# A change to a kernel

A Trainium2 kernel in raw Bass. Each change is traced through the code before it is run; then its result is given, and at the end why.

## The inputs

From the reference program:

~~~python
D_MODEL = 1024
BATCH = 1
SEQ = 256
DEPTH = 1
ROPE_THETA = 500000.0
EPS = 1e-6
Q_BLOCK = 128
A_HEADS = 8
A_KV_HEADS = 2
A_HEAD_DIM = 64
A_ROT_DIM = A_HEAD_DIM // 4
IDX_HEADS = 8
IDX_DIM = 64
IDX_ROT_DIM = IDX_DIM // 4
INDEX_TOPK_MAX = 256
B_HEADS = 8
B_Q_RANK = 256
B_KV_RANK = 128
B_NOPE_DIM = 64
B_ROPE_DIM = 32
B_V_DIM = 64
D_FF = 2816
CONV_WIDTH = 3
A_Q_W = A_HEADS * A_HEAD_DIM
A_KV_W = A_KV_HEADS * A_HEAD_DIM
IDX_Q_W = IDX_HEADS * IDX_DIM
B_OUT_W = B_HEADS * B_V_DIM
IN_SPLITS = [A_Q_W, A_KV_W, A_KV_W, IDX_Q_W, IDX_DIM, IDX_HEADS,
             B_Q_RANK, B_KV_RANK, B_ROPE_DIM, D_MODEL, D_MODEL]
IN_PROJ_W = int(sum(IN_SPLITS))
IN_OFFSETS = [int(o) for o in np.cumsum(IN_SPLITS)[:-1]]
DEPTH_2 = 2
N_MIXERS = 2
N_A_LAYERS = (DEPTH_2 + 1) // 2
N_B_LAYERS = DEPTH_2 // 2
HGRN_EXPAND = 128
HGRN_HEADS = D_MODEL // HGRN_EXPAND
HGRN_FDIM = HGRN_HEADS * HGRN_EXPAND
HGRN_IDIM = D_MODEL // HGRN_HEADS
HGRN_CHUNK = 64
ATTN_HEADS = 8
def setup_inputs(seed=0):
    out = dict(first_inputs(seed))
    for name, value in second_inputs(seed + 1).items():
        if name != "x":
            out[name + "_2"] = value
    return out
def setup_inputs(seed=0):
    import zlib
    import numpy as np
    out = dict(_drawn_inputs(seed))
    spreads = {}
    factors = {'idx_k_norm_g': 3.418,
     'q_a_norm_g': 8.0,
     'kv_a_norm_g': 8.0,
     'norm_ffn_g': 3.147,
     'conv_b': 5.811,
     'norm_mix_2': 3.91,
     'norm_ffn_2': 3.038,
     'hgrn_lb_logits_2': 6.549,
     'hgrn_out_norm_2': 4.887,
     'final_norm_2': 2.829}
    for name, (base, spread) in spreads.items():
        noise = np.random.default_rng([zlib.crc32(name.encode()), seed]).standard_normal(out[name].shape)
        drawn = base * np.exp(spread * noise) if base else spread * noise
        out[name] = __import__('jax').numpy.asarray(drawn.astype(out[name].dtype))
    for name, factor in factors.items():
        out[name] = (out[name] * factor).astype(out[name].dtype)
    return out
~~~

## The kernel

This version passes the check below. Parts that the changes do not touch are left out, as marked.

~~~python
import math
from contextlib import ExitStack
import concourse.bass as bass
import numpy as np
from concourse import mybir
F32 = mybir.dt.float32
F32R = mybir.dt.float32r
I32 = mybir.dt.int32
ALU = mybir.AluOpType
ACT = mybir.ActivationFunctionType
AX_X = mybir.AxisListType.X
P = 128
S = 256
TT = S // P
# ... lines 15 to 18 left out
HEADS = 8
# ... lines 20 to 26 left out
BIAS_LEN = 384
# ... lines 28 to 36 left out
FAR = 1.0e30
UNSEEN = 2.0 ** 100
# ... lines 39 to 44 stand in the diff
    c = np.zeros((P, K_END), np.float32)
    c[:, K_ID:K_ID + P] = np.eye(P)
    dist = S - 1 - np.arange(BIAS_LEN)
# ... lines 48 to 51 left out
    for j in range(BIAS_LEN):
# ... lines 53 to 134 left out
def build(nc, a, out):
    granules, G = plan_granules()
    RING = 3
    GW = 2048
    QK = (2, 3, 4, 5, 6, 7, 8, 9)
    ahead2 = {16: (8,), 17: (9,), 18: (10,), 19: (11,), 20: (12,), 21: (13, 14), 22: (15,)}
    with ExitStack() as ctx:
        def sb(name, shape, dt=F32):
            return ctx.enter_context(nc.sbuf_tensor(name, shape, dt))
        raw = sb("raw", [P, RING, GW])
        w_hi = sb("w_hi", [P, RING, GW], F32R)
        w_lo = sb("w_lo", [P, RING, GW], F32R)
        x_both = sb("x_both", [P, DC, 2, S], F32R)
        x_hi, x_lo = x_both[:, :, 0, :], x_both[:, :, 1, :]
# ... lines 149 to 154 left out
        vcol = sb("vcol", [P, 3, 88])
        stat = sb("stat", [P, 196])
        ident_r = sb("ident_r", [P, P], F32R)
        unseen = sb("unseen", [P, 2, TT, S], F32R)
# ... lines 159 to 165 stand in the diff
            v = work[0:parts, start:start + n]
            names = "abcd"[:len(dims)]
# ... lines 168 to 172 left out
        qi_T = region(7632, HEADS, S, parts=HD)
        qb_T = region(7632, HEADS, S, parts=BQ)
        qa_T = region(9680, HEADS, S, parts=HD)
        kb_T = region(11728, HEADS, S, parts=BQ)
# ... lines 177 to 180 left out
        v_b = region(16592, TT, 512)
# ... lines 182 to 190 left out
        bias_row = xn[0:HEADS, 1, 0:BIAS_LEN]
# ... lines 192 to 210 left out
        km_T = region(2048, HEADS, S)
        v_m = region(4096, TT, D)
        bias = region(6144, HEADS, S)
# ... lines 214 to 231 left out
        ssq_half, var_half = stat[:, 160:178], stat[:, 178:196]
        trig = sb("trig", [P, 2, TT, 24])
# ... lines 234 to 240 stand in the diff
            row_ready half_turned half_hi half_lo grow_in last_gate og_part og_scaled f_half f_sum q_half q_sum
            proj_copied gate_copied ssq6_ready var6_ready rstd6_ready c_scaled idx_ready qk_ready kr_ready
            group_done group_copied uq_part dots_done relu_done relu_used qb_copied qb_ready kv_copied
# ... lines 244 to 250 left out
        raw_in = [ctx.enter_context(nc.semaphore(f"raw_in{i}")) for i in range(RING)]
        x_in = [ctx.enter_context(nc.semaphore(f"x_in{i}")) for i in range(TT)]
        block = ctx.enter_context(nc.Block())
        def granule_views(n):
            name, layer, k0, kc, c0, cols = granules[n]
            dst = raw[:, n % RING, 0:kc * cols].rearrange("p (c n) -> p c n", c=kc)
            return dst, cols
# ... lines 258 to 278 left out
        def _(sp):
            def load(n, i=None, step=None):
                name, layer, k0, kc, c0, cols = granules[n]
# ... lines 282 to 293 left out
                if n >= RING:
                    sp.wait_ge(s["lo_ready"], more + (n - RING + 1))
                sp.dma_start(dst, src).then_inc(raw_in[n % RING], 16)
# ... lines 297 to 307 left out
            dst, cols = granule_views(0)
            c0 = granules[0][4]
            sp.dma_start(dst[:, 0:2, :], first[:, 0:2, c0:c0 + cols]).then_inc(s["first_in"], 16)
            sp.dma_start(dst[:, 2:4, :], first[:, 2:4, c0:c0 + cols]).then_inc(raw_in[0], 16)
# ... lines 312 to 314 left out
            for j in range(3):
                sp.dma_start(vrow[44 * (j % 2):44 * (j % 2) + 44, 1 + j // 2, :], taps[j]).then_inc(s["taps_in"], 16)
            sp.dma_start(vrow[44:88, 2, :], a["conv_b"][0].rearrange("(c p) -> c p", p=P)).then_inc(s["taps_in"], 16)
# ... lines 318 to 328 left out
            sp.dma_start(out[0, 0:P, :], h[:, 0, :]).then_inc(s["out_done"], 16)
            sp.wait_ge(s["out_b"], 2)
            sp.dma_start(out[0, P:S, 512:D], h[:, 1, 512:D]).then_inc(s["out_done"], 16)
            sp.wait_ge(s["out_done"], 48)
        @block.gpsimd
        def _(pool):
# ... lines 335 to 339 left out
            pool.dma_start(pos_i[:, :], a["positions"][0].rearrange("(t p) -> p t", p=P), allow_slow_non_contiguous=True).then_inc(s["pos_in"], 16)
            pool.dma_start(table[0:NBUCKET, :], a["rel_bias_table_2"]).then_inc(s["table_in"], 16)
# ... lines 342 to 347 left out
            pool.wait_ge(s["hi_ready"], 1)
            pool.dma_start(const[:, K_BUCKET:K_END], a["const"][:, K_BUCKET:K_END]).then_inc(s["shapes_in"], 16)
            pool.dma_start(posrow_i, a["positions"][0].partition_broadcast(P)).then_inc(s["posrow_in"], 16)
            pool.dma_start(g_ik, a["idx_k_norm_g"][0].partition_broadcast(P)).then_inc(s["gain_in"], 16)
# ... lines 352 to 374 left out
            pool.dma_start(g_final[:, :], a["norm_final_g"].partition_broadcast(P)).then_inc(s["final_in"], 16)
# ... lines 376 to 382 left out
            for t in range(TT):
                power(var[:, 6 + t:7 + t], rstd[:, 6 + t:7 + t], s["var_ready"], 6 + 2 * t, s["rstd_ready"])
                if t == 0:
                    n = G["hf"]
                    pool.wait_ge(s["row_ready"], step(3, 0, 1))
                    pool.wait_ge(s["hi_ready"], n + 1)
                    pool.wait_ge(s["lo_ready"], n)
                    pool.tensor_tensor(w_lo[:, n % RING, :], raw[:, n % RING, :], f32(w_hi[:, n % RING, :]), ALU.subtract).then_inc(s["lo_ready"], 1)
            for t in range(TT):
                power(var[:, 4 + t:5 + t], rstd[:, 4 + t:5 + t], s["var_ready"], 8, s["rstd_ready"])
            for t in range(TT):
# ... lines 394 to 396 left out
                pool.tensor_tensor(h[:, t, :], scaled[:, t, :], rstd[:, 4 + t:5 + t].broadcast_to((P, D)), ALU.mult).then_inc(s["h_final"], 1)
# ... lines 398 to 402 left out
            pool.wait_ge(s["og_scaled"], 3)
            gain(5, a["norm_ffn_2"][0])
# ... lines 405 to 410 stand in the diff
            for m in range(7, 9):
                inverse_rms(m)
        @block.scalar
        def _(act):
            then = Chain(act, s["act_step"])
            def hi(n, i=None):
                more, turns = (0, 0) if i is None else (6 * i, 32 * i)
                _, _, _, kc, _, cols = granules[n]
                act.wait_ge(raw_in[n % RING], turns + 16 * (n // RING + 1))
                if n >= RING:
                    act.wait_ge(s["products_done"], more + (n - RING + 1))
                act.activation(w_hi[:, n % RING, 0:kc * cols], raw[:, n % RING, 0:kc * cols], ACT.Copy).then_inc(s["hi_ready"], 1)
# ... lines 423 to 425 left out
            def first_operand_hi(c0, c1):
                for c in range(c0, c1):
                    if c % 2 == 0:
                        act.wait_ge(s["xt_done"], c // 2 + 1)
                    act.activation(x_hi[:, c, :], ps[:, c // 2, 256 * (c % 2):256 * (c % 2) + 256], ACT.Copy,
                                   scale=vcol[:, 0, V_MIX1 + c:V_MIX1 + c + 1]).then_inc(s["xhi_ready"], 1)
            def operand_hi(k, t, half, scale=1.0):
                act.wait_ge(s["half_turned"], step(k, t, half))
                act.activation(x_hi[:, 4 * half:4 * half + 4, P * t:P * t + P],
                               ps[:, turned(k, t, half), :].rearrange("p (a b) -> p a b", a=4), ACT.Copy, scale=scale).then_inc(s["half_hi"], 1)
# ... lines 436 to 442 left out
            def units(first, count, scale, psum_scores, copy_o, extra):
                def exps(u):
                    act.wait_ge(s["neg_ready"], u + 1)
                    for j in range(2):
                        src, dst = psum_scores(u, j)
                        ins = act.activation(dst, src, ACT.Exp, scale=scale(u),
                                             bias=neg_max[:, 2 * (u % 2) + j:2 * (u % 2) + j + 1],
# ... lines 450 to 457 left out
                for u in range(first, first + count):
# ... lines 459 to 464 left out
                    act.activation(dst, ps[:, u % 2, 0:n], ACT.Copy).then_inc(s["probT_copied"], 1)
# ... lines 466 to 474 left out
            act.dma_start(const[:, K_ID:K_ID + P], a["const"][:, K_ID:K_ID + P]).then_inc(s["const_in"], 16)
            act.dma_start(vrow[V_MIX1:V_MIX1 + 8, 0, :], a["norm_mix_g"].rearrange("l (c p) -> (l c) p", p=P)).then_inc(s["mix_in"], 16)
            for r, name in ((V_LB, "hgrn_lb_logits_2"), (V_CQ, "q_a_norm_g"), (V_CKV, "kv_a_norm_g")):
                v = a[name]
                v = v.rearrange("l (c p) -> (l c) p", p=P)
                act.dma_start(vrow[r:r + v.shape[0], 0, :], v).then_inc(s["small_in"], 16)
            act.wait_ge(s["vrow_T"], 1)
# ... lines 482 to 488 stand in the diff
            act.wait_ge(raw_in[0], 16)
            act.activation(w_hi[:, 0, first_cols:2 * first_cols], raw[:, 0, first_cols:2 * first_cols], ACT.Copy).then_inc(s["hi_ready"], 1)
            first_operand_hi(4, 8)
# ... lines 492 to 495 left out
            def copy_proj(b):
                c0, c1 = IN_BLOCKS[b]
                act.wait_ge(s["products_done"], 2 * b + 2)
                bank = 4 + 2 * (b % 2)
                act.wait_ge(s["rstd_ready"], 2)
                for t in range(TT):
                    ins = act.activation(proj[:, t, c0:c1], ps[:, bank + t, 0:c1 - c0], ACT.Copy, scale=rstd[:, t:t + 1])
                ins.then_inc(s["proj_copied"], 1)
            def copy_gate(b, last, bank):
                act.wait_ge(s["products_done"], last + 1)
                act.wait_ge(s["gate_scale"], 1)
# ... lines 507 to 509 left out
            def group(n, dst, src):
                act.wait_ge(s["group_done"], n + 1)
                act.activation(dst, src, ACT.Copy).then_inc(s["group_copied"], 1)
# ... lines 513 to 522 left out
            act.activation(ident_r[:, :], ident, ACT.Copy).then_inc(s["ident_ready"], 1)
# ... lines 524 to 533 left out
            for i, (c0, n) in ((1, (C_CQ, 256)), (2, (C_CKV, P))):
                for t in range(TT):
                    ins = act.activation(proj[:, t, c0:c0 + n], proj[:, t, c0:c0 + n], ACT.Copy, scale=rstd6[:, 2 * i + t:2 * i + t + 1])
            ins.then_inc(s["c_scaled"], 1)
            act.wait_ge(s["taps_T"], 1)
            act.activation(vcol[:, 1:3, :].rearrange("p g n -> p (g n)"), ps[:, 3, 0:176], ACT.Copy)
# ... lines 540 to 547 stand in the diff
                act.wait_ge(s["group_done"], 1 + c // 2)
                act.activation(hid_hi[:, c, :], ps[:, GROUP_BANKS[c // 2], 256 * (c % 2):256 * (c % 2) + 256], ACT.Copy,
                               scale=vcol[:, 0, V_CQ + c:V_CQ + c + 1]).then_inc(s["hhi_ready"], 1)
# ... lines 551 to 554 left out
            group(7, kb_T[HD:BQ, :, :], ps[HD:BQ, GROUP_BANKS[7], 0:S].unsqueeze(1).broadcast_to((BQ - HD, HEADS, S)))
# ... lines 556 to 562 left out
            act.wait_ge(s["products_done"], G["uk"] + 1)
            for bank in range(2):
# ... lines 565 to 576 stand in the diff
                group(8 + j, qb_T[:, 2 * j:2 * j + 2, :].rearrange("p a b -> p (a b)"), ps[0:BQ, GROUP_BANKS[8 + j], :])
            group(12, ka_T.rearrange("p a b -> p (a b)"), ps[0:HD, GROUP_BANKS[12], :])
# ... lines 579 to 582 left out
            def copy_o1(u):
                t, j = u % 2, (u % 8) // 2
                dst = (hid_hi if u < 8 else o_T if u < 12 else x_hi)[:, j, P * t:P * t + P]
# ... lines 586 to 591 stand in the diff
                if u < 2:
                    hi(g0 + 1 + u)
# ... lines 594 to 597 left out
                if u == 12:
                    act.wait_ge(s["o_copied"], 12)
                    act.activation(x_hi[:, 0:2, :], o_T[:, 0:2, :], ACT.Copy).then_inc(s["ohi_ready"], 1)
# ... lines 601 to 628 left out
            def ffn(n0, f):
                def take(p, half, n, i=None):
                    act.wait_ge(s["products_done"], (n + 1) if i is None else 6 * i + (n + 1))
                    src = early if (p, half) == (1, 0) else ps[:, 2 * half:2 * half + 2, :]
                    act.activation(up[:, p % 2, 2 * half:2 * half + 2, :], src[:, :, S:2 * S],
                                   ACT.Copy).then_inc(s["up_half"], 1)
                def conv_start(p, half, i=None):
                    par = p % 2
                    first = 2 * (PAIRS * f + p) + half + 1
                    act.wait_ge(s["up_taken"], first if i is None else 4 * i + first)
                    for ft in (2 * half, 2 * half + 1):
# ... lines 640 to 643 left out
                        act.activation(conv[:, par, ft, :], up[:, par, ft, :], ACT.Identity, scale=last, bias=bias_c).then_inc(s["conv_first"], 1)
                def silu(p, i=None):
                    par = p % 2
                    P0 = PAIRS * f + p
                    if f == 0:
                        if p == PAIRS - 1:
                            act.wait_ge(s["last_gate"], 1)
                        else:
                            act.wait_ge(s["conv_done"], P0 + 1 if i is None else 2 * i + (P0 + 1))
                        src = conv[:, par, 0:2, :]
                    else:
                        act.wait_ge(s["up_taken"], 2 * P0 + 1 if i is None else 4 * i + (2 * P0 + 1))
                        src = up[:, par, 0:2, :]
                    act.activation(act_g[:, par, :], src.rearrange("p a b -> p (a b)"), ACT.Silu).then_inc(s["gated"], 1)
                def post_hi(p, i=None):
                    par = p % 2
                    P0 = PAIRS * f + p
                    act.wait_ge(s["hid_ready"], P0 + 1 if i is None else 2 * i + (P0 + 1))
                    if p == PAIRS - 1:
                        act.wait_ge(s["products_done"], n0 + 31)
                    act.activation(hid_hi[:, 2 * par:2 * par + 2, :].rearrange("p a b -> p (a b)"), hid[:, par, :],
                                   ACT.Copy).then_inc(s["hhi_ready"], 1)
# ... lines 666 to 733 left out
            act.dma_start(g_final[:, :], a["final_norm_2"].partition_broadcast(P)).then_inc(s["final2_in"], 16)
            act.dma_start(masks, a["pair_masks"]).then_inc(s["masks_in"], 16)
            for j in range(4):
                act.wait_ge(s["products_done"], nf + j + 1)
                act.activation(K[:, 2 * j:2 * j + 2, :], fq_sums(j)[:, :, S:2 * S], ACT.Copy).then_inc(s["f_half"], 1)
# ... lines 739 to 741 left out
            for j in range(4):
                act.wait_ge(s["products_done"], nf + 5 + j)
                act.activation(Q[:, 2 * j:2 * j + 2, :], fq_sums(4 + j)[:, :, S:2 * S], ACT.Copy).then_inc(s["q_half"], 1)
# ... lines 745 to 749 left out
            def copy_block(b):
                bank = 4 + 2 * (b % 2)
                act.wait_ge(s["products_done"], nf + 8 + 2 * b + 2)
                c = 512 * (b % 2)
                dst = (inp if b < 2 else ogate)[:, :, c:c + 512]
                act.activation(dst, ps[:, bank:bank + 2, :], ACT.Copy if b < 2 else ACT.Sigmoid).then_inc(
                    s["inp_copied"] if b < 2 else s["og_copied"], 1)
            def copy_gate_tile(t):
                act.wait_ge(s["og_part"] if t == 0 else s["products_done"], 1 if t == 0 else nf + 16)
# ... lines 759 to 766 left out
            def copy_corner(level, s0, n):
                act.wait_ge(s["pairs_done"], level + 1)
# ... lines 769 to 771 left out
            nh = nf + 8
# ... lines 773 to 786 left out
            act.activation(pairs_x, ps[:, 4:6, :].rearrange("p a (b c) -> p (a b) c", c=P), ACT.Copy).then_inc(s["cross_copied"], 1)
# ... lines 788 to 794 left out
            hi(nh + 9)
# ... lines 796 to 799 left out
            hi(nh + 10)
            operand_hi(4, 1, 0)
            operand_hi(4, 1, 1)
            hi(nh + 11)
# ... lines 804 to 812 stand in the diff
                act.wait_ge(s["products_done"], n + 1)
                dst = (km_T if i % 2 else qm_T)[:, 2 * (i // 2):2 * (i // 2) + 2, :].rearrange("p a b -> p (a b)")
                act.activation(dst, ps[:, 6 + i % 2, :], ACT.Copy, scale=1.0 if i % 2 else MOBA_SCALE).then_inc(s["mqk_copied"], 1)
            def copy_v(b):
                if b == 0:
                    act.wait_ge(s["products_done"], nm + 2)
                    act.activation(v_m[:, :, 0:512], ps[:, 0:2, :], ACT.Copy).then_inc(s["mv_copied"], 1)
                    return
                for t in range(TT):
                    act.wait_ge(s["mv_part"] if t == 0 else s["products_done"], 1 if t == 0 else nm + 12)
                    act.activation(v_m[:, t, 512:D], ps[:, 6 + t, :], ACT.Copy).then_inc(s["mv_copied"], 1)
# ... lines 824 to 826 left out
            def first_exps(u):
                act.wait_ge(s["neg_ready"], u + 1)
                for j in range(2):
                    src, dst = scores2(u, j)
                    ins = act.activation(dst, src, ACT.Exp, scale=1.0, bias=neg_max[:, j:j + 1], accum_out=row_sum[:, j:j + 1])
                ins.then_inc(s["exp_done"], 1)
            def copy_o2(u):
                t, j = (u - 16) % 2, (u - 16) // 2
                dst = (hid_hi if j < 2 else x_hi)[:, 2 * j:2 * j + 2, P * t:P * t + P]
                act.activation(dst,
                               ps[:, 4 + u % 2, 0:256].rearrange("p (a b) -> p a b", a=2), ACT.Copy).then_inc(s["mo_hi"], 1)
# ... lines 838 to 858 left out
            def scale_half(t):
                act.wait_ge(s["rstd_ready"], 17 + t)
                act.wait_ge(s["half_scaled"], t + 1)
                act.activation(h[:, t, 0:512], scaled[:, t, 0:512], ACT.Copy, scale=rstd[:, 16 + t:17 + t]).then_inc(s["out_a"], 1)
# ... lines 863 to 871 left out
            act.dma_start(out[0, P:S, 0:512], h[:, 1, 0:512]).then_inc(s["out_done"], 16)
        @block.vector
        def _(dve):
            then = Chain(dve, s["dve_step"])
            def lo(n, i=None):
                _, _, _, kc, _, cols = granules[n]
                sl = slice(0, kc * cols)
                dve.wait_ge(s["hi_ready"], (n + 1) if i is None else 6 * i + (n + 1))
                dve.tensor_tensor(w_lo[:, n % RING, sl], raw[:, n % RING, sl], f32(w_hi[:, n % RING, sl]), ALU.subtract).then_inc(s["lo_ready"], 1)
            def lo_of(*ns):
                for n in ns:
# ... lines 883 to 889 stand in the diff
            def operand_lo(k, t, half, scale=1.0):
                dve.wait_ge(s["half_hi"], step(k, t, half))
                at = (slice(None), slice(4 * half, 4 * half + 4), slice(P * t, P * t + P))
                dve.scalar_tensor_tensor(x_lo[at], ps[:, turned(k, t, half), :].rearrange("p (a b) -> p a b", a=4), scale,
                                         f32(x_hi[at]), ALU.mult, ALU.subtract).then_inc(s["half_lo"], 1)
# ... lines 895 to 916 left out
            def add_columns(n0, bank):
                dve.wait_ge(s["products_done"], n0 + 2)
# ... lines 919 to 933 left out
            def out_adds(n0, parts, bank):
                def adds(t):
                    dve.wait_ge(s["part_done"] if t == 0 else s["products_done"], parts if t == 0 else n0 + 4)
                    add(t, 1, bank + t)
                return adds
            def down_ready(n_last, parts, t, c):
# ... lines 940 to 943 left out
                else:
                    dve.wait_ge(s["products_done"], n_last + 1)
# ... lines 946 to 954 left out
            def first_lo(half, ready):
# ... lines 956 to 961 stand in the diff
            first_operand_lo(4, 8)
# ... lines 963 to 967 left out
            dve.tensor_scalar(half_rstd, rstd[:, 0:2], 0.5, None, ALU.mult).then_inc(s["gate_scale"], 1)
# ... lines 969 to 972 left out
            dve.tensor_scalar(w_idx.rearrange("p (t h) -> p t h", t=TT), proj[:, :, C_IW:C_IW + HEADS], HEADS ** -0.5, None, ALU.mult)
            dve.wait_ge(s["pos_in"], 16)
            dve.wait_ge(s["warmed"], 1)
            then(dve.tensor_copy(pos_col, pos_i[:, :]))
            dve.wait_ge(s["shapes_in"], 16)
# ... lines 978 to 1001 left out
            dve.wait_ge(s["gain_in"], 16)
# ... lines 1003 to 1006 left out
            dve.wait_ge(s["posrow_in"], 16)
# ... lines 1008 to 1077 left out
            rotate(proj[:, :, C_QB:C_QB + 768], HEADS, BQ, HD, 16, 8, pool_tmp).then_inc(s["qb_ready"], 1)
            g0 = G["gate"]
# ... lines 1080 to 1086 stand in the diff
                c = 2 * (u % 2)
                n = S if u < 16 or u % 2 == 1 else P
                src = ps[:, 2 + u % 2, 0:2 * n].rearrange("p (a b) -> p a b", a=2)
                if u >= 16:
# ... lines 1091 to 1097 stand in the diff
                    add = (add_b if u < 8 else add_a)[:, u % 2, :].unsqueeze(1).broadcast_to((P, 2, S))
                    if u == 8:
# ... lines 1100 to 1131 left out
            def lo_half(n, half):
                _, _, _, kc, _, cols = granules[n]
                sl = slice(kc * cols // 2 * half, kc * cols // 2 * half + kc * cols // 2)
                dve.wait_ge(s["hi_ready"], n + 1)
# ... lines 1136 to 1144 left out
            def gate_branch_b(c):
                dve.wait_ge(s["products_done"], g0 + 7 + c)
# ... lines 1147 to 1154 left out
            def bounds(u):
                if u == 9:
                    dve.wait_ge(s["taps_done"], 1)
# ... lines 1158 to 1335 left out
            dve.wait_ge(s["final_in"], 16)
# ... lines 1337 to 1367 left out
            dve.wait_ge(s["masks_in"], 16)
            def choose(level):
                dve.wait_ge(s["pairs_done"], level + 1)
                if level >= 1:
                    dve.wait_ge(s["pairs_used"], level)
                m = masks[:, level, :].unsqueeze(1).broadcast_to((P, TT * HEADS, NEAR))
                dve.copy_predicated(near, m, ps[:, level % 2, :].rearrange("p (a b) -> p a b", b=NEAR)).then_inc(s["pairs_used"], 1)
# ... lines 1375 to 1378 left out
            for b in (2, 4, 8, 16, 32, 64):
                total[b] = tot[:, at:at + HEADS * S // b]
                at += HEADS * S // b
            def wider(b):
                both = total[b].rearrange("p (g w) -> p g w", w=2)
                n = HEADS * S // (2 * b)
                k = flat(K).rearrange("p (g w) -> p g w", w=2 * b)[:, :, 0:b]
                q = flat(QA).rearrange("p (g w) -> p g w", w=2 * b)[:, :, b:2 * b]
                if b == 64:
                    half = both.rearrange("p (h t) w -> p h t w", t=TT)
                    dve.tensor_tensor(QA[:, :, P + b:S], QA[:, :, P + b:S], half[:, :, 1, 0:1].broadcast_to((P, HEADS, b)), ALU.mult)
                    dve.tensor_tensor(K[:, :, 0:b], K[:, :, 0:b], half[:, :, 0, 1:2].broadcast_to((P, HEADS, b)),
                                      ALU.mult).then_inc(s["x_ready"], 1)
                    return
                if 2 * b in total:
                    dve.tensor_tensor(total[2 * b].unsqueeze(2), both[:, :, 0:1], both[:, :, 1:2], ALU.mult)
                dve.tensor_tensor(q, q, both[:, :, 0:1].broadcast_to((P, n, b)), ALU.mult)
                dve.tensor_tensor(k, k, both[:, :, 1:2].broadcast_to((P, n, b)), ALU.mult).then_inc(s["x_ready"], 1)
# ... lines 1397 to 1399 left out
            dve.tensor_tensor(flat(QA), flat(Q), flat(F), ALU.mult).then_inc(s["x_ready"], 1)
            lo(nf + 10)
# ... lines 1402 to 1412 stand in the diff
                    lo(nh + 8)
            def gain_gate(t, c):
# ... lines 1415 to 1422 left out
            dve.tensor_tensor(v, v, g_row[:, 0:512].unsqueeze(1).broadcast_to((P, TT, 512)), ALU.mult).then_inc(s["og_scaled"], 1)
# ... lines 1424 to 1430 left out
            lo(nh + 9)
# ... lines 1432 to 1466 left out
            def mout_adds(t):
                for c in range(2):
                    dve.wait_ge(s["part_done"] if t == 0 else s["products_done"], 9 + c if t == 0 else no + 3 + c)
# ... lines 1470 to 1472 left out
            def add_last(t, c):
                if (t, c) == (1, 1):
                    dve.wait_ge(s["products_done"], G["end"])
# ... lines 1476 to 1504 left out
        def _(pe):
            parts = ((x_hi, w_hi), (x_hi, w_lo), (x_lo, w_hi))
            hid_parts = ((hid_hi, w_hi), (hid_hi, w_lo), (hid_lo, w_hi))
            def split_ready(n, i=None):
                pe.wait_ge(s["lo_ready"], (n + 1) if i is None else 6 * i + (n + 1))
            def token_product(n, chunks, bank, first, last, ops=parts, i=None, ready=None, part=None, by_tile=False):
                if part != 1:
                    split_ready(n, i)
                _, _, _, kc, _, cols = granules[n]
# ... lines 1514 to 1532 left out
            def token_tile(n, t, chunks, bank, first, last, ops=parts, ready=None, signals=(), between={}, by_column=False):
                split_ready(n)
                _, _, _, kc, _, cols = granules[n]
                wide = cols // 512
                order = [(kk, c) for c in range(wide) for kk in range(kc)] if by_column else [(kk, c) for kk in range(kc) for c in range(wide)]
                for at, (kk, c) in enumerate(order):
                    for turn in between.get(at, ()):
                        turn_half(*turn)
                    if ready and c == 0:
                        ready(t, chunks + kk)
                    w0 = kk * cols + 512 * c
                    for q, (x, w) in enumerate(ops):
                        ins = pe.matmul(ps[:, bank + 2 * c + t, :], x[:, chunks + kk, P * t:P * t + P], w[:, n % RING, w0:w0 + 512],
                                        start=(first and kk == 0 and q == 0), stop=(last and kk == kc - 1 and q == 2))
                    if at in signals:
                        ins.then_inc(s["part_done"], 1)
                if t == 1:
                    ins.then_inc(s["products_done"], 1)
                return ins
            def feature_product(n, bank, i=None, ready=None):
# ... lines 1553 to 1560 left out
                ins.then_inc(s["products_done"], 1)
            def feature_both(n, bank, i=None):
# ... lines 1563 to 1572 left out
                ins.then_inc(s["products_done"], 1)
            def feature_high(n, banks, t, ready=None, f_turns={}):
                pe.wait_ge(s["hi_ready"], n + 1)
# ... lines 1576 to 1583 left out
            def feature_low(n, banks):
# ... lines 1585 to 1589 left out
                ins.then_inc(s["products_done"], 1)
# ... lines 1591 to 1606 left out
            def keep_busy(bank, count):
                for _ in range(count):
                    pe.matmul(ps[:, bank, 0:P], ident, ident, start=True, stop=True)
            def turn_x(t):
                pe.wait_ge(x_in[t], 16)
                for c in range(DC):
# ... lines 1613 to 1620 stand in the diff
                    ins = pe.transpose(ps[:, turned(k, t, half), P * c:P * c + P], xn[:, t, 512 * half + P * c:512 * half + P * c + P], ident)
                ins.then_inc(s["half_turned"], 1)
            def operand_ready(k):
                def ready(t, c):
                    if c % 4 == 0:
# ... lines 1626 to 1632 stand in the diff
            turn_x(1)
            keep_busy(7, 2)
            def in_block(b, k):
# ... lines 1636 to 1655 stand in the diff
            in_block(1, 0)
            pe.wait_ge(s["taps_in"], 16 * 4)
            for g in range(2):
                ins = pe.transpose(ps[:, 3, 88 * g:88 * g + 88], vrow[0:88, 1 + g, :], ident[0:88, 0:88])
            pe.wait_ge(s["small_in"], 16 * 3)
            pe.transpose(ps[:, 3, 176:176 + V_END], vrow[0:V_END, 0, :], ident[0:V_END, 0:V_END]).then_inc(s["taps_T"], 1)
            pe.wait_ge(s["table_in"], 16)
            pe.wait_ge(s["setup"], 2)
            pe.wait_ge(s["shapes_in"], 16)
            pe.matmul(ps[0:HEADS, 2, 0:BIAS_LEN], table[:, :], const[0:NBUCKET + 1, K_BUCKET:K_BUCKET + BIAS_LEN],
# ... lines 1666 to 1677 left out
            pe.wait_ge(s["taps_done"], 1)
            pe.wait_ge(s["bias_sb"], 1)
# ... lines 1680 to 1708 left out
            ins.then_inc(s["products_done"], 1)
# ... lines 1710 to 1715 left out
            ins.then_inc(s["products_done"], 1)
            n = G["uq"]
            split_ready(n)
            for t in range(TT):
# ... lines 1720 to 1726 left out
                ins.then_inc(s["uq_part"] if t == 0 else s["products_done"], 1)
# ... lines 1728 to 1730 left out
            pe.wait_ge(s["kv_copied"], 1)
# ... lines 1732 to 1915 left out
            def products(level):
                if level >= 1:
                    pe.wait_ge(s["x_ready"], level)
                if level < 6:
                    n, first, apart, bank = NEAR, range(0, P, NEAR), 0, level % 2
                    if level >= 2:
                        pe.wait_ge(s["pairs_used"], level - 1)
# ... lines 1923 to 1928 left out
                for t in range(TT):
                    for head in range(HEADS):
                        at = n * (HEADS * t + head)
# ... lines 1932 to 1936 left out
            nh = nf + 8
            for n in range(8):
# ... lines 1939 to 1943 left out
                if n < 6:
                    token_product(nh + n, 4 * (n % 2), bank, n % 2 == 0, n % 2 == 1)
                else:
                    ins = token_tile(nh + n, 0, 4 * (n % 2), bank, n == 6, n == 7)
                    if n == 7:
                        ins.then_inc(s["og_part"], 1)
                if n == 0:
# ... lines 1951 to 1956 stand in the diff
                ins = pe.matmul(ps[:, 4 + head // 4, P * (head % 4):P * (head % 4) + P], K[:, head, 0:P], QA[:, head, P:S], start=True, stop=True)
            ins.then_inc(s["cross_done"], 1)
            pe.wait_ge(s["pairs_copied"], 3)
            pe.wait_ge(s["inp_copied"], 2)
            def values(t):
                for head in range(HEADS):
                    dst = ps[:, t + 2 * (head // 4), P * (head % 4):P * (head % 4) + P]
                    cols = slice(P * head, P * head + P)
                    ins = pe.matmul(dst, pairs[:, t, head, :], inp[:, t, cols], start=True, stop=(t == 0))
                    if t == 1:
# ... lines 1967 to 1973 stand in the diff
            out_product(G["hout"], 4, 6, 4, [(4, 1, 0), (4, 1, 1)], {1: [(5, 0, 0)], 2: [(5, 0, 1)]})
# ... lines 1975 to 1981 left out
            def values_high(t):
                for g in range(2):
                    pe.wait_ge(s["hi_ready"], nm + g + 1)
                    for k in range(4):
                        ready(t, 4 * g + k)
                        for x in (x_hi, x_lo):
                            pe.matmul(ps[:, t, :], x[:, 4 * g + k, P * t:P * t + P], w_hi[:, (nm + g) % RING, 512 * k:512 * k + 512],
                                      start=(g == 0 and k == 0 and x is x_hi), stop=False)
            def values_low(t, g):
                split_ready(nm + g)
                for k in range(4):
                    ins = pe.matmul(ps[:, t, :], x_hi[:, 4 * g + k, P * t:P * t + P], w_lo[:, (nm + g) % RING, 512 * k:512 * k + 512],
                                    start=False, stop=(g == 1 and k == 3))
                if t == 1:
                    ins.then_inc(s["products_done"], 1)
# ... lines 1997 to 2076 left out
~~~

## The check

Each version is built for the chip and then run in the instruction-level simulator with its race detector on. The run must end, and the outputs must be finite and agree with the reference within bounds. A version can fail by a data race, a semaphore race, a deadlock, NaN or inf, wrong values, a read of memory that it has not written, or a refusal by the build. The simulator fills memory that was never written with NaN and refuses most reads of bytes that still belong to an earlier tile.

## Change 1, to the kernel above

~~~diff
--- before.py
+++ after.py
@@ -39,6 +39,7 @@
 V_MIX1, V_LB, V_CQ, V_CKV, V_END = 0, 8, 24, 26, 27
 K_ID, K_BUCKET, K_FREQ, K_END = 0, 128, 128 + BIAS_LEN, 128 + BIAS_LEN + 24
 MASKED_BY_DVE = range(6, 13)
+COPIES = 16
 MASKED_LEVELS = [1, 2, 4, 8, 16]
 NEAR = 32
 def shape_constants():
@@ -159,7 +160,7 @@
         add_b, add_a = unseen[:, 0], unseen[:, 1]
         work = sb("work", [P, 20688])
         ps = ctx.enter_context(nc.psum_tensor("ps", [P, 8, 512], F32))
-        bias_scratch = nc.dram_tensor("bias_scratch", (P, HEADS, BIAS_LEN), F32, kind="Internal").ap()
+        bias_scratch = nc.dram_tensor("bias_scratch", (COPIES, HEADS, BIAS_LEN), F32, kind="Internal").ap()
         ident = const[:, K_ID:K_ID + P]
         def region(start, *dims, parts=P):
             n = int(np.prod(dims))
@@ -234,7 +235,7 @@
         ang = sb("ang", [P, 4, TT * 24])
         pos_i = sb("pos_i", [P, TT], I32)
         table = sb("table", [NBUCKET + 1, HEADS])
-        names = """small_in mix_in first_in first_hi first_lo gate_scale taps_in pos_in posrow_in const_in shapes_in gain_in table_in masks_in final_in final2_in bias_out bias_in out_done
+        names = """small_in mix_in first_in first_hi first_lo gate_scale first_x taps_in pos_in posrow_in const_in shapes_in gain_in table_in masks_in final_in final2_in bias_out bias_in out_done
             setup warmed vrow_T vcol_done taps_T taps_done bias_ps bias_sb trig_ready
             hi_ready lo_ready products_done
             ssq_ready var_ready rstd_ready  xt_done xhi_ready xlo_ready h_added scaled_done h_final last_added half_scaled half_ready out_a out_b
@@ -405,6 +406,10 @@
             inverse_rms(5)
             pool.wait_ge(s["row_ready"], step(5, 1, 1))
             gain(6, a["norm_mix_2"][1])
+            pool.wait_ge(s["bias_out"], 16)
+            for r in range(0, P, COPIES):
+                skew = bass.AP(bias_scratch.tensor, P - 1 - r, [[HEADS * BIAS_LEN - 1, COPIES], [BIAS_LEN, HEADS], [1, S]])
+                pool.dma_start(bias[r:r + COPIES], skew).then_inc(s["bias_in"], 16)
             inverse_rms(6)
             pool.wait_ge(s["row_ready"], step(6, 1, 1))
             gain(7, a["norm_ffn_2"][1])
@@ -482,7 +487,6 @@
             act.activation(vcol[:, 0, 0:8], ps[:, 4, 0:8], ACT.Copy).then_inc(s["vcol_done"], 1)
             act.wait_ge(s["vcol_done"], 1)
             first_cols = 2 * granules[0][5]
-            first_operand_hi(0, 2)
             act.wait_ge(s["first_in"], 16)
             act.activation(w_hi[:, 0, 0:first_cols], raw[:, 0, 0:first_cols], ACT.Copy).then_inc(s["first_hi"], 1)
             first_operand_hi(2, 4)
@@ -540,8 +544,7 @@
             act.activation(vcol[:, 0, 8:V_END], ps[:, 3, 184:176 + V_END], ACT.Copy).then_inc(s["taps_done"], 1)
             act.wait_ge(s["bias_ps"], 1)
             act.activation(bias_row[:, :], ps[0:HEADS, 2, 0:BIAS_LEN], ACT.Copy).then_inc(s["bias_sb"], 1)
-            act.wait_ge(s["bias_sb"], 1)
-            act.dma_start(bias_scratch.rearrange("t h j -> h t j"), bias_row.unsqueeze(1).broadcast_to((HEADS, P, BIAS_LEN))).then_inc(s["bias_out"], 16)
+            act.wait_ge(s["taps_done"], 1)
             hi(5)
             copy_proj(1)
             for c in range(3):
@@ -565,12 +568,14 @@
                 src = ps[:, bank, :].rearrange("p (a b) -> p a b", a=2)
                 act.activation(kb_T[0:HD, 4 * bank:4 * bank + 3:2, :], src[0:HD], ACT.Copy)
                 act.activation(kb_T[0:HD, 4 * bank + 1:4 * bank + 4:2, :], src[HD:P], ACT.Copy)
-            act.wait_ge(s["products_done"], G["uv"] + 1)
-            act.activation(v_b, ps[:, 2:4, :], ACT.Copy).then_inc(s["kv_copied"], 1)
-            for t in range(TT):
+            def copy_qb(t):
                 act.wait_ge(s["uq_part"] if t == 0 else s["products_done"], 1 if t == 0 else G["uq"] + 1)
                 act.activation(proj[:, t, C_QB:C_QB + 768].rearrange("p (a b) -> p a b", a=2), ps[:, 6 - 2 * t:8 - 2 * t, 0:384],
                                ACT.Copy).then_inc(s["qb_copied"], 1)
+            copy_qb(0)
+            act.wait_ge(s["products_done"], G["uv"] + 1)
+            act.activation(v_b, ps[:, 2:4, :], ACT.Copy).then_inc(s["kv_copied"], 1)
+            copy_qb(1)
             g0 = G["gate"]
             hi_of(12, g0)
             for j in range(4):
@@ -586,6 +591,9 @@
                 act.activation(dst, ps[:, 4 + u % 2, 0:P], ACT.Copy).then_inc(s["o_copied"], 1)
             bb, ba = G["branch_b"], G["branch_a"]
             def fill_work(u):
+                if u == 8:
+                    act.wait_ge(s["bias_sb"], 1)
+                    act.dma_start(bias_scratch.rearrange("t h j -> h t j"), bias_row.unsqueeze(1).broadcast_to((HEADS, COPIES, BIAS_LEN))).then_inc(s["bias_out"], 16)
                 if u == 10:
                     act.wait_ge(s["lb_ready"], 1)
                     act.activation(lb_tmp, lb_tmp, ACT.Exp).then_inc(s["lb_ready"], 1)
@@ -804,9 +812,6 @@
             border(5, 5, G["ffn1"])
             ffn(G["ffn1"], 1)
             border(6, 6, G["mq"])
-            act.wait_ge(s["bias_out"], 16)
-            skew = bass.AP(bias_scratch.tensor, P - 1, [[HEADS * BIAS_LEN - 1, P], [BIAS_LEN, HEADS], [1, S]])
-            act.dma_start(bias, skew).then_inc(s["bias_in"], 16)
             nm = G["mq"]
             def copy_qk(i):
                 n = nm + QK[i]
@@ -883,7 +888,10 @@
                     lo(n)
             def first_operand_lo(c0, c1):
                 for c in range(c0, c1):
-                    dve.wait_ge(s["xhi_ready"], 2 * (c // 2) + 2)
+                    if c < 2:
+                        dve.wait_ge(s["first_x"], c + 1)
+                    else:
+                        dve.wait_ge(s["xhi_ready"], 2 * (c // 2))
                     dve.scalar_tensor_tensor(x_lo[:, c, :], ps[:, c // 2, 256 * (c % 2):256 * (c % 2) + 256],
                                              vcol[:, 0, V_MIX1 + c:V_MIX1 + c + 1], f32(x_hi[:, c, :]),
                                              ALU.mult, ALU.subtract).then_inc(s["xlo_ready"], 1)
@@ -956,6 +964,11 @@
                 sl = slice(first_cols * half, first_cols * half + first_cols)
                 dve.wait_ge(ready, 1)
                 return dve.tensor_tensor(w_lo[:, 0, sl], raw[:, 0, sl], f32(w_hi[:, 0, sl]), ALU.subtract)
+            dve.wait_ge(s["vcol_done"], 1)
+            dve.wait_ge(s["xt_done"], 1)
+            for c in range(2):
+                dve.tensor_scalar(x_hi[:, c, :], ps[:, 0, 256 * c:256 * c + 256], vcol[:, 0, V_MIX1 + c:V_MIX1 + c + 1], None,
+                                  ALU.mult).then_inc(s["first_x"], 1)
             first_operand_lo(0, 4)
             first_lo(0, s["first_hi"])
             first_lo(1, s["hi_ready"]).then_inc(s["lo_ready"], 1)
@@ -1080,7 +1093,7 @@
             lo(12)
             largest()
             lo(g0)
-            ROUNDS = {0: 1, 2: 1, 3: 1, 4: 1}
+            ROUNDS = {0: 1, 1: 1, 3: 1, 4: 1}
             assert 4 + sum(ROUNDS.values()) == TOPK // 8
             def maxima(u):
                 dve.wait_ge(s["scores_done"], u + 1)
@@ -1091,7 +1104,7 @@
                     j = (u - 16) // 2
                     biased = probm[:, u % 2, :, 0:n]
                     if u == 16:
-                        dve.wait_ge(s["bias_in"], 16)
+                        dve.wait_ge(s["bias_in"], 16 * (P // COPIES))
                     then(dve.tensor_tensor(biased, src, bias[:, 2 * j:2 * j + 2, S - n:S], ALU.add))
                     src = biased
                 elif u in MASKED_BY_DVE:
@@ -1402,11 +1415,13 @@
             dve.wait_ge(s["x_ready"], 1)
             nh = nf + 8
             for level in range(8):
-                if level < 6:
+                if level < 5:
                     choose(level)
                 if level >= 1:
                     dve.wait_ge(s["pairs_done"], level + 1)
                     wider(2 ** (level - 1))
+                if level == 5:
+                    choose(level)
                 if level < 5:
                     lo(nh + 3 + level)
                 if level == 6:
@@ -1613,8 +1628,11 @@
                     ins = pe.transpose(ps[:, c // 2, 256 * (c % 2) + P * t:256 * (c % 2) + P * t + P], h[:, t, P * c:P * c + P], ident)
                     if t == 1 and c % 2 == 1:
                         ins.then_inc(s["xt_done"], 1)
-            def first_ready(c):
-                pe.wait_ge(s["xlo_ready"], c + 1)
+            def first_ready(c, low):
+                if low:
+                    pe.wait_ge(s["xlo_ready"], c + 1)
+                else:
+                    pe.wait_ge(s["first_x"] if c < 2 else s["xhi_ready"], c + 1 if c < 2 else c - 1)
             def turn_half(k, t, half):
                 pe.wait_ge(s["row_ready"], step(k, t, half))
                 for c in range(4):
@@ -1626,7 +1644,7 @@
                         pe.wait_ge(s["half_lo"], step(k, t, c // 4))
                 return ready
             pe.wait_ge(s["const_in"], 16)
-            keep_busy(7, 4)
+            keep_busy(7, 2)
             turn_x(0)
             pe.wait_ge(s["mix_in"], 16)
             pe.transpose(ps[:, 4, 0:8], vrow[0:8, 0, :], ident[0:8, 0:8]).then_inc(s["vrow_T"], 1)
@@ -1636,20 +1654,22 @@
                 token_product(2 * b + k, 4 * k, 4 + 2 * (b % 2), k == 0, k == 1)
             def first_product(n, chunks):
                 _, _, _, kc, _, cols = granules[n]
-                for low in range(2):
-                    if low:
-                        split_ready(n)
-                    for k in range(kc):
-                        if not low:
-                            first_ready(chunks + k)
-                            if n == 0 and k == 0:
-                                pe.wait_ge(s["first_hi"], 1)
-                            if n == 1 or k == 2:
-                                pe.wait_ge(s["hi_ready"], n + 1)
-                        for t in range(TT):
-                            for x, w in (((x_hi, w_lo),) if low else ((x_hi, w_hi), (x_lo, w_hi))):
-                                ins = pe.matmul(ps[:, 4 + t, 0:cols], x[:, chunks + k, P * t:P * t + P], w[:, n % RING, cols * k:cols * k + cols],
-                                                start=(n == 0 and not low and k == 0 and x is x_hi), stop=(n == 1 and low == 1 and k == kc - 1))
+                for k0 in (0, 2):
+                    if n == 0 and k0 == 0:
+                        pe.wait_ge(s["first_hi"], 1)
+                    else:
+                        pe.wait_ge(s["hi_ready"], n + 1)
+                    for x in (x_hi, x_lo):
+                        for k in (k0, k0 + 1):
+                            first_ready(chunks + k, x is x_lo)
+                            for t in range(TT):
+                                pe.matmul(ps[:, 4 + t, 0:cols], x[:, chunks + k, P * t:P * t + P], w_hi[:, n % RING, cols * k:cols * k + cols],
+                                          start=(n == 0 and k == 0 and x is x_hi), stop=False)
+                split_ready(n)
+                for k in range(kc):
+                    for t in range(TT):
+                        ins = pe.matmul(ps[:, 4 + t, 0:cols], x_hi[:, chunks + k, P * t:P * t + P], w_lo[:, n % RING, cols * k:cols * k + cols],
+                                        start=False, stop=(n == 1 and k == kc - 1))
                 ins.then_inc(s["products_done"], 1)
             first_product(0, 0)
             first_product(1, 4)
@@ -1951,6 +1971,7 @@
                     pe.wait_ge(s["q_ready"], 4)
                     pe.wait_ge(s["f_ready"], 1)
                 products(n)
+            token_tile(nh + 6, 1, 0, 6, True, False)
             pe.wait_ge(s["x_ready"], 8)
             pe.wait_ge(s["og_copied"], 1)
             for head in range(HEADS):
@@ -1967,7 +1988,6 @@
                         ins = pe.matmul(dst, pairs_x[:, head, :], inp[:, 0, cols], start=False, stop=True)
                 ins.then_inc(s["o_done"], 1)
             values(0)
-            token_tile(nh + 6, 1, 0, 6, True, False)
             pe.wait_ge(s["cross_copied"], 1)
             values(1)
             token_tile(nh + 7, 1, 4, 6, False, True, between={1: [(4, 0, 0)], 2: [(4, 0, 1)]})
~~~

### Trace

**Step 1. Hunks in order.**
- `COPIES = 16` is a new constant. `bias_scratch` shrinks from 128 to 16 copies of (8, 384).
- Semaphore `first_x` is added.
- Pool gains a wait on `bias_out` and 8 skewed DMAs into `bias` (work columns 6144 to 8191), each incrementing `bias_in`. The ACT skew DMA is removed.
- ACT loses `first_operand_hi(0, 2)`. DVE now writes x_hi chunks 0 and 1 from bank 0.
- ACT waits on `taps_done` where it waited on `bias_sb`. The `bias_out` DMA moves to `fill_work(8)`.
- ACT copies qb tile 0 before `v_b`.
- `first_operand_lo`, `first_ready` and `first_product` are recounted and reordered.
- `ROUNDS` moves a round from unit 2 to unit 1. The `bias_in` wait becomes 128.
- `choose(5)` goes after `wider(16)`. `keep_busy` goes from 4 to 2. `token_tile(nh + 6, 1, ...)` moves earlier.

**Step 2. Scratch addresses.** For row i of group r the source element is 127 - r + i*(3072 - 1) + 384h + s = 3072i + 384h + (127 - (r+i) + s).
- r=0, i=0: column 127+s, at most 382.
- r=64, i=5: 58+s.
- r=112, i=15: 0+s.

All stay inside copy i (i ≤ 15) and inside 384 columns. The old form gave 127-p+s for partition p, so the values agree. The groups r = 0, 16, ..., 112 fill all 128 partitions once.

**Step 3. Bias DMA counts.** Eight DMAs of 16 give 128, and `16 * (P // COPIES)` = 128. The wait is for the full total, so early engine completions from a later DMA cannot satisfy it wrongly, which is the shared-semaphore hazard that the Trainium skill's DMA page warns about. The writer of the scratch signals `bias_out`, and Pool waits for 16 before reading it. The transfer neither casts nor transposes, so a Pool queue is legal. Each has 128 runs of 1 KiB, a small descriptor count.

**Step 4. Lifetime of `bias_row`.** It is `xn[0:HEADS, 1, 0:BIAS_LEN]`, written by ACT with `bias_sb`. It is now read by a DMA issued at unit 8. Does anything overwrite xn row 1 before the DMA finishes? The printed readers of xn are the `turn_half` transposes, after `row_ready`, which belong to the borders following attention. The xn writer and its wait are in left-out lines. Nothing printed writes xn between. This stays an open risk, with no fault visible. The DMA issue itself waits on `bias_sb`, which is met long before.

**Step 5. Lifetime of `bias`.** The destination is work 6144 to 8191. Earlier it was filled after `ffn(G["ffn1"], 1)`; now it is filled once `row_ready` reaches `step(5, 1, 1)`, so it is live through ffn1. The HGRN users precede that row being ready, because its sums follow the hout products. `qi_T` and `qb_T` at 7632 are layer-0 data. Do `up`, `conv`, `act_g` or `hid` lie there? Their regions are left out. The neighbouring `km_T` (2048) and `v_m` (4096) are written after border 6 and end at 6144, so they do not overlap. No printed line shows a collision.

**Step 6. Can Pool block?** Its new wait is on a DMA from layer 0, and the preceding wait is a layer-1 row. `inverse_rms(6)` comes after only issuing, so no cycle arises. The DVE wait of 128 is at unit 16, after that.

**Step 7. First operand, DVE side.** DVE waits `vcol_done` 1 and `xt_done` 1. The latter increments at t=1, c=1, so bank 0 holds both tiles of chunks 0 and 1. It writes x_hi[0] (first_x 1) and x_hi[1] (first_x 2). The low pass for c=0 waits 1, for c=1 waits 2. The DRAIN is no visibility fence for a same-engine read, and these semaphore waits supply one. The operands are one PSUM tensor, a [P,1] SBUF scalar and an SBUF output, all legal.

**Step 8. Recounted `xhi_ready`.** ACT now increments for c=2..7, reaching 6. The low pass waits 2 for c=2,3, 4 for c=4,5 and 6 for c=6,7, each matching a finished pair. That also keeps DVE from reading a bank while ACT reads it. PE waits c-1: 1 for chunk 2, 6 for chunk 7. Correct. Further waiters in left-out lines cannot be excluded.

**Step 9. `first_product`.** For n=0, k0=0: `first_hi` 1, x_hi chunks 0,1, then x_lo with `xlo_ready` 1,2. For k0=2: `hi_ready` 1. For n=1: `hi_ready` 2, chunks 4 to 7. `start` is true only for n=0, k=0, x_hi, once in bank 4 and once in bank 5; the later k=1 products add. The low weights follow `split_ready`; the stop is at n=1, k=3. The three product kinds are all present once.

ACT's read of `ps[:, 4, 0:8]` must precede the bank 4 matmul: `first_hi` comes from ACT after `vcol_done`, so it does. DVE needs `xhi_ready` 2 and `first_hi`, neither waiting on a product, so there is no cycle.

**Step 10. `taps_done` wait.** ACT later uses vcol V_CQ columns as scale. The activation writing 8:V_END carries `taps_done`, so the substituted wait covers exactly that write. `bias_sb` is still waited for at its new DMA.

**Step 11. qb copies.** `copy_qb(0)` waits `uq_part` before ACT raises `kv_copied`. PE runs uq before its printed `pe.wait_ge(s["kv_copied"], 1)`, and uq uses banks 6,7 and 4,5 against 2,3 for `v_b`. The old block had no `hi` between these copies, so uq's weights were already requested. No cycle shows; lines 1720 to 1726 are unseen.

**Step 12. `ROUNDS`.** The sum stays 4, the assert holds, and the last round is still unit 4, before the unit 8 mask use.

**Step 13. `choose(5)` after `wider(16)`.** At level 5 `wider` raises `x_ready` to 6, so PE may run `products(6)` while `choose(5)` still reads bank 1. Before, the in-order DVE queue placed that read earlier. Does level 6 write bank 1? The level 6 branch is left out. Sixteen blocks of 32 need one bank, and banks 0, 2 and 3 are also unclaimed by the projections in 4 to 7, so a collision is possible but not shown. Inside choose, `pairs_used` 5 is met. QA and K changes do not touch `near`. `values(1)` rewrites bank 1 only after `pairs_copied` 3.

**Step 14. Early tile of nh+6.** It writes bank 6+1 = 7, and needs lo(nh+6), already needed by tile 0. Bank 7's earlier block was drained by the same `copy_block(1)` that freed bank 6. The cross products use 4,5 and still wait `og_copied`. `products_done` keeps its order: nh+6 before nh+7. The slot is freed only after its last reader.

**Step 15. Weighing.** Every count and address that is printed agrees. The riskiest accesses are the early `bias` fill during ffn1, for which `pool.wait_ge(s["row_ready"], step(5, 1, 1))` inside the printed sequence is the ordering line, and bank 1 under `choose(5)`. Neither shows a fault; both rest partly on unseen regions. The forecast is a pass, and a race would be the likeliest failure.

Verdict before the run: it passes the check (chance of passing: 68 in 100).

### Result

The version passed the check. It also gave the right result on a Trainium2 chip.

## Why change 1 passed

A near version failed with a data race:

~~~text
RaceCondition: Single-core race (core 0)
READ(vcol) without proper synchronization with prior op WRITE(vcol) which is Activation instruction #38, but this READ is only synchronized with Activation instructions through #36.
Prior Instruction I-638 : ACT Activation out=[dt.float32@vcol_set+8:[[264, 128], [1, 19]]] in=[dt.float32@ps_set+1720:[[4096, 128], [1, 19]], 0, 1, 0] func=ActivationFunctionType.Copy  update:S[taps_done]++1
[cut]
~~~

From that version to this one:

~~~diff
--- before.py
+++ after.py
@@ -545,4 +545,5 @@
             act.wait_ge(s["bias_ps"], 1)
             act.activation(bias_row[:, :], ps[0:HEADS, 2, 0:BIAS_LEN], ACT.Copy).then_inc(s["bias_sb"], 1)
+            act.wait_ge(s["taps_done"], 1)
             hi(5)
             copy_proj(1)
@@ -1093,5 +1094,5 @@
             largest()
             lo(g0)
-            ROUNDS = {0: 1, 1: 1, 4: 2}
+            ROUNDS = {0: 1, 1: 1, 3: 1, 4: 1}
             assert 4 + sum(ROUNDS.values()) == TOPK // 8
             def maxima(u):
~~~

The place where this change could most easily break is the removed pair around the `bias_out` DMA on ACT. The old `act.wait_ge(s["bias_sb"], 1)` stood behind the activation that writes `vcol[:, 0, 8:V_END]`. In ACT's in-order stream, waiting for the later bias-row copy also covered that earlier write. Once the DMA moved to `fill_work(8)`, the wait went with it, while the following activations still read `vcol[:, 0, V_CQ + c:V_CQ + c + 1]` as their scale.

`act.wait_ge(s["taps_done"], 1)` keeps this right: the increment sits on the writing activation itself.

The near version differs by exactly that line, and by `ROUNDS`, which touches no vcol. Its message names the write as I-638, output `vcol_set+8`, 19 columns (8 to 26), `update:S[taps_done]`, Activation instruction #38, with the read synchronized only through #36. The reader is cut; likely it is the V_CQ scale read on ACT.

The rule comes from the message: a write needs a completion wait or an explicit drain before its read. The Trainium skill's VectorE page supports it for the chip, reporting a stale ScalarE accumulator output when used as the next op's `scale`. The reads here come later than the next op, so harm on a chip is unclear and not run.

The trace in hindsight. The forecast was right. Step 10 decided it: it ties the substituted wait to the vcol write and its V_CQ scale reads, though it does not say that the old `bias_sb` wait had covered them. Step 15 then ranks the `bias` fill and bank 1 as riskiest and omits this access.

Step 3 holds in "Each has 128 runs of 1 KiB": 16 partitions times 8 heads is 128 runs, and 256 floats is 1 KiB. Steps 4, 5, 11, 13 and 14 rested on left-out lines or guesses. The pass settles, for the checker, the doubts on `bias_row`, the early `bias` fill and bank 1 under `choose(5)`; the chip run shows a right result only.

To carry over. When a DMA and the wait before it are moved later on, or off, an engine's stream, list the earlier writes that the wait also covered, and check that each later same-engine scale read still follows a wait that covers its writer's completion, or an explicit drain.
